# A change to a kernel

A Trainium2 kernel in Tile. Each change is traced through the code before it is run; then its result is given, and at the end why.

## The inputs

From the reference program:

~~~python
D_MODEL = 1024
BATCH = 1
SEQ = 256
DEPTH = 2
RMS_EPS = 1e-6
D_FF = 2816
SSD_WIDTH = D_MODEL
SSD_HEADDIM = 64
SSD_HEADS = SSD_WIDTH // SSD_HEADDIM
SSD_GROUPS = 2
SSD_HPG = SSD_HEADS // SSD_GROUPS
SSD_STATE = 128
SSD_CONV = 5
SSD_CHUNK = 128
SSD_XBC = SSD_WIDTH + 2 * SSD_GROUPS * SSD_STATE
MLA_HEADS = 8
MLA_Q_LORA = D_MODEL // 4
MLA_KV_LORA = D_MODEL // 8
MLA_NOPE = 64
MLA_ROPE = 32
MLA_QK = MLA_NOPE + MLA_ROPE
MLA_V = 64
MLA_WIDTH = MLA_HEADS * MLA_V
ROPE_BASE = 10000.0
ATTN_BLOCK = 128
CONV_WIDTH = D_MODEL // 2
CONV_GROUPS = 8
CONV_K = 3
D_MIX = SSD_WIDTH + MLA_WIDTH + CONV_WIDTH
IN_SIZES = (SSD_WIDTH, SSD_XBC, 2 * SSD_HEADS, MLA_Q_LORA, MLA_KV_LORA, MLA_ROPE, CONV_WIDTH, CONV_WIDTH, CONV_WIDTH)
D_IN = SSD_WIDTH + SSD_XBC + 2 * SSD_HEADS + MLA_Q_LORA + MLA_KV_LORA + MLA_ROPE + 3 * CONV_WIDTH
kernel_name = 'hybrid_ssd_mla_conv_macaron_encoder'
~~~

The reference program's inputs, by name, type and shape:

~~~text
x: float32 [1, 256, 1024]
positions: int32 [1, 256]
ffn1_norm: float32 [2, 1024]
ffn1_w_gate: float32 [2, 1024, 2816]
ffn1_w_up: float32 [2, 1024, 2816]
ffn1_w_down: float32 [2, 2816, 1024]
mix_norm: float32 [2, 1024]
w_in: float32 [2, 1024, 4544]
ssd_conv_w: float32 [2, 5, 1536]
ssd_conv_b: float32 [2, 1536]
ssd_dt_bias: float32 [2, 2, 16]
ssd_a_log: float32 [2, 2, 16]
ssd_d: float32 [2, 16]
ssd_norm: float32 [2, 1024]
mla_q_norm: float32 [2, 256]
mla_w_uq: float32 [2, 256, 768]
mla_kv_norm: float32 [2, 128]
mla_w_ukv: float32 [2, 128, 1024]
mla_q_head_norm: float32 [2, 96]
mla_k_head_norm: float32 [2, 96]
mla_out_norm: float32 [2, 512]
conv_w: float32 [2, 3, 512]
conv_out_norm: float32 [2, 512]
w_out: float32 [2, 2048, 1024]
ffn2_norm: float32 [2, 1024]
ffn2_w_gate: float32 [2, 1024, 2816]
ffn2_w_up: float32 [2, 1024, 2816]
ffn2_w_down: float32 [2, 2816, 1024]
~~~

## The kernel

This version passes the check below. Parts that the changes do not touch are left out, as marked.

~~~python
import math
from contextlib import ExitStack
import concourse.bass as bass
import concourse.tile as tile
from concourse import mybir
from concourse._compat import with_exitstack
from concourse.masks import make_identity
F32 = mybir.dt.float32
F32R = mybir.dt.float32r
I32 = mybir.dt.int32
AF = mybir.ActivationFunctionType
ALU = mybir.AluOpType
AX = mybir.AxisListType
PSUM = bass.MemoryType.PSUM
P = 128
D = 1024
S = 256
NT = S // P
KT = D // P
DEPTH = 2
FF = 2816
EPS = 1e-6
H = 16
HD = 64
NH = 8
QK = 96
HALF = 16
OFF_Z, OFF_XBC, OFF_DT = 0, 1024, 2560
OFF_CH, OFF_CB, OFF_CC = 3008, 3520, 4032
TQ = 448
MAGIC = 12582912.0
BF16 = mybir.dt.bfloat16
AHEAD_DMA, AHEAD_SPLIT = 2, 2
WB, NT2, NT1 = 6, 15, 13
ORDER = [('x', 4), ('c', 0), ('u', 0), ('x', 5), ('x', 1), ('c', 1), ('x', 3), ('x', 0), ('x', 2), ('c', 2), ('c', 3), ('c', 4), ('z', 3), ('c', 5), ('z', 1), ('z', 2)]
SIDE = {'latents': 4, 'cb': 9, 'decays': 6, 'f3': 17, 'qT': 12, 'kT': 13, 'xs0': 18, 'xs1': 22, 'mla': 14, 'mla_b': 1, 'mla_c': 2, 'st': 26, 'mla_out': 23, 'mla_end': 29, 'conv_out': 28, 'conv_end': 30, 'ssd': 18, 'ssd_b': 4, 'end0': 31, 'turn0': 36, 'end1': 40, 'turn1': 42}
POOL_FFN, POOL_MIX = [0, 1, 2, 3, 4, 6], [2, 3, 11, 12, 14, 16, 17, 20, 21, 22, 23, 25, 26, 27, 32, 34, 36, 38, 39, 40, 41, 42, 45, 49]
FREE_FFN, FREE_MIX = [], [4, 5]
GROUP = 2
PRE, GET_N, GET_KT = 4, 1, 7
WARM, X_AT, TURN_AT, RS_GATE, POOL_FIRST, SCALE_ACT = 6, 0, (1, 0), 2, [], [0, 2]
POOL_SUMS = [9, 10, 12]
KC = -0.703952253
KA, KB, KK = 10.0 / (3.0 * KC ** 2), 5.0 / KC ** 4, 0.375 * KC ** 5
@with_exitstack
def trunk(ctx: ExitStack, tc: tile.TileContext, I: dict, out: bass.AP):
    nc = tc.nc
    V, A, T, G = nc.vector, nc.scalar, nc.tensor, nc.gpsimd
    const = ctx.enter_context(tc.tile_pool(name="const", bufs=1))
    par = ctx.enter_context(tc.tile_pool(name="par", bufs=1))
    res = ctx.enter_context(tc.tile_pool(name="res", bufs=1))
    rawp = ctx.enter_context(tc.tile_pool(name="raw", bufs=3))
    whi = ctx.enter_context(tc.tile_pool(name="whi", bufs=WB))
    wlo = ctx.enter_context(tc.tile_pool(name="wlo", bufs=WB))
    t2k = ctx.enter_context(tc.tile_pool(name="t2k", bufs=NT2))
    t1k = ctx.enter_context(tc.tile_pool(name="t1k", bufs=NT1))
    ykp = ctx.enter_context(tc.tile_pool(name="yk", bufs=4))
    b4p = ctx.enter_context(tc.tile_pool(name="b4", bufs=6))
    mixp = ctx.enter_context(tc.tile_pool(name="mix", bufs=1))
    sm = ctx.enter_context(tc.tile_pool(name="sm", bufs=8))
    psp = ctx.enter_context(tc.tile_pool(name="ps", bufs=8, space=PSUM))
    uid = [0]
    def nm(s):
        uid[0] += 1
        return f"{s}{uid[0]}"
    def bank():
        return psp.tile([P, 512], F32, tag="ps", name=nm("ps"))
    def t2():
        return t2k.tile([P, 512], F32, tag="t2", name=nm("t2"))
    def t2r():
        return t2k.tile([P, 512], F32R, tag="t2", name=nm("t2r"))
    def t1():
        return t1k.tile([P, S], F32, tag="t1", name=nm("t1"))
    def small(n, dt=F32):
        if n <= 8:
            return sm.tile([P, 8], dt, tag="s8", name=nm("sm"), bufs=48)[:, :n]
        return sm.tile([P, 64], dt, tag="s64", name=nm("sm"))[:, :n]
    idle = const.tile([P, P], BF16, name="idle")
    V.memset(idle, 0.0)
    pw = bank()
    for _ in range(WARM):
        T.matmul(pw, idle, idle.unsqueeze(1).to_broadcast([P, 4, P]), start=True, stop=True)
    x = res.tile([P, NT, D], F32, name="x")
    def load_x(t):
        for c in range(2):
            cs = slice(c * 512, (c + 1) * 512)
            nc.sync.dma_start(out=x[:, t, cs], in_=I["x"][0, t * P:(t + 1) * P, cs])
    load_x(0)
    ident = const.tile([P, P], F32, name="ident")
    make_identity(nc, ident)
    def tri(name, op, mult):
        t = const.tile([P, P], F32, name=name)
        G.memset(t, 1.0)
        G.affine_select(out=t, in_=t, compare_op=op, fill=0.0, base=0,
                        pattern=[[-mult, P]], channel_multiplier=mult)
        return t
    SL = tri("SL", ALU.is_gt, 1)
    LI = tri("LI", ALU.is_ge, 1)
    SU = tri("SU", ALU.is_gt, -1)
    UI = tri("UI", ALU.is_ge, -1)
    identb = const.tile([P, P], BF16, name="identb")
    A.activation(out=identb, in_=ident, func=AF.Copy)
    neg = const.tile([P, 2, P], BF16, name="neg")
    sel = const.tile([P, 32], BF16, name="sel")
    inv = const.tile([P, HALF], F32, name="inv")
    def derived_constants():
        for d, m in enumerate((UI, LI)):
            behind(V.tensor_scalar(out=neg[:, d, :], in0=m, scalar1=-1.0, scalar2=1e30, op0=ALU.add, op1=ALU.mult), st["recent"])
        s2 = small(32)
        behind(V.tensor_tensor(out=s2, in0=ident[:, 0:32], in1=ident[:, 32:64], op=ALU.add), st["recent"])
        behind(V.tensor_tensor(out=sel, in0=s2, in1=ident[:, 64:96], op=ALU.add), st["recent"])
        for i in range(HALF):
            G.memset(inv[:, i:i + 1], float(10000.0 ** (-i / HALF)))
    def columns(l, name, dma, srcs, width=P):
        rows = t2()[:, :width]
        n = 0
        at = {}
        for key, src in srcs:
            m = src.shape[0]
            behind(dma.dma_start(out=rows[n:n + m, :], in_=src), st["split_pool"])
            at[key] = n
            n += m
        def turn():
            ps = bank()
            T.transpose(ps[:width, :n], rows[:n, :], ident[:n, :n])
            pt = par.tile([width, n], F32, name=f"{name}{l}")
            V.tensor_copy(pt, ps[:width, :n])
            for key, n0 in at.items():
                params[l][key] = lambda i=0, n0=n0: pt[:, n0 + i:n0 + i + 1]
            return pt, at
        return turn
    def chunks(a):
        return a.rearrange("(c p) -> c p", p=P)
    def load_params(l, dma):
# ... lines 135 to 142 left out
        br = par.tile([P, 144], F32, name=f"br{l}")
        o = 0
        for key, src in (("gq", I["mla_q_head_norm"][l, 64:QK]), ("gk", I["mla_k_head_norm"][l, 64:QK]),
                         ("dtb", I["ssd_dt_bias"][l].rearrange("a b -> (a b)")),
                         ("al", I["ssd_a_log"][l].rearrange("a b -> (a b)")), ("d", I["ssd_d"][l])):
            m = src.shape[0]
            behind(dma.dma_start(out=br[:, o:o + m], in_=src.partition_broadcast(P)), st["split_pool"])
            prm[key] = br[:, o:o + m]
            o += m
        def turn():
            pt, at = turn_pt()
            for n0, n1, c in ((at["cw"], at["cw"] + 72, 0.5), (at["mn"], at["mn"] + 8, KK), (at["mx"], at["mx"] + 16, KK)):
                behind(V.tensor_scalar(out=pt[:, n0:n1], in0=pt[:, n0:n1], scalar1=c, scalar2=None, op0=ALU.mult),
                       st["recent"])
            hd, _ = turn_hd()
            behind(V.tensor_scalar(out=hd[:64, 0:1], in0=hd[:64, 0:1], scalar1=float(QK) ** -0.5, scalar2=None,
                                   op0=ALU.mult), st["recent"])
            G.memset(hd[64:QK, :], 1.0)
            behind(V.tensor_scalar(out=prm["gq"], in0=prm["gq"], scalar1=float(QK) ** -0.5, scalar2=None, op0=ALU.mult),
                   st["recent"])
        return turn
    specs = []
    def cols(w, l, c0, n):
        return w[l, :, c0:c0 + n].rearrange("(k p) f -> p k f", p=P)
    def add(ap, shape, units):
        specs.append((ap, shape, units))
    two = [(slice(None), slice(0, P)), (slice(None), slice(P, 256))]
    kk = [(slice(0, 4), slice(None)), (slice(4, 8), slice(None))]
    rr = [(slice(0, 1), slice(None)), (slice(1, 2), slice(None))]
    def rows2(ap):
        add(ap.rearrange("(k p) f -> p k f", p=P), (2, D), rr)
    def spec_ffn(l, n):
        wg, wu, wd = I[f"{n}_w_gate"], I[f"{n}_w_up"], I[f"{n}_w_down"]
        def gu(j):
            add(cols(wg, l, j * 256, 256), (KT, 256), kk if j == 0 else two)
            add(cols(wu, l, j * 256, 256), (KT, 256), kk if j == 0 else two)
        nj = FF // 256
        for j in range(nj):
            gu(j)
            if j > 0:
                rows2(wd[l, (j - 1) * 256:j * 256, :])
        rows2(wd[l, FF - 256:FF, :])
    def spec_mix(l):
        w = I["w_in"]
        for q in range(2):
            add(w[l, q * 512:(q + 1) * 512, OFF_DT:OFF_DT + TQ].rearrange("(k p) f -> p k f", p=P),
                (4, TQ), [(slice(0, 2), slice(None)), (slice(2, 4), slice(None))])
        add(cols(w, l, OFF_Z, 256), (KT, 256), kk)
        for kind, i in ORDER:
            if kind == "x":
                add(cols(w, l, OFF_XBC + i * 256, 256), (KT, 256), two)
            elif kind == "c":
                add(cols(w, l, (OFF_CC, OFF_CH, OFF_CB)[i % 3] + i // 3 * 256, 256), (KT, 256), two)
            elif kind == "z":
                add(cols(w, l, OFF_Z + i * 256, 256), (KT, 256), kk)
            else:
                add(I["mla_w_uq"][l].rearrange("(k p) f -> p k f", p=P), (2, 768), rr)
                add(I["mla_w_ukv"][l].rearrange("(k p) f -> p k f", p=P), (1, 1024),
                    [(slice(0, 1), slice(None))])
        for c in (6, 7, 4, 5, 0, 1, 2, 3):
            rows2(I["w_out"][l, c * 256:(c + 1) * 256, :])
    pool_units, free_units = set(), set()
    for l in range(DEPTH):
        for n in ("ffn1", "mix", "ffn2"):
            first = sum(len(s[2]) for s in specs)
            if n == "mix":
                spec_mix(l)
            else:
                spec_ffn(l, n)
            if not first:
                pool_units.update(POOL_FIRST)
            if first:
                pool_units.update(first + i for i in (POOL_MIX if n == "mix" else POOL_FFN))
                free_units.update(first + i for i in (FREE_MIX if n == "mix" else FREE_FFN))
    raws, units, splits = {}, {}, {}
    st = {"dma": 0, "unit": 0, "use": 0, "pool": pool_units.__contains__, "gate_act": None, "gate_dve": None, "split_pool": None, "recent": None, "turned": None}
    flat = [(c, u) for c, s in enumerate(specs) for u in range(len(s[2]))]
    def issue_dma(c):
        ap, (a, b), _ = specs[c]
        r = rawp.tile([P, 2048], F32, tag="raw", name=nm("raw"))
        v = r[:, :a * b].rearrange("p (a b) -> p a b", b=b)
        raws[c] = v
        if c > 1:
            nc.sync.dma_start(out=v, in_=ap)
            return
        for q in range(2):
            nc.sync.dma_start(out=v[:, q * 4:q * 4 + 4], in_=ap[:, q * 4:q * 4 + 4])
            if c == 0 and q == X_AT:
                load_x(1)
    def issue_split(i):
        c, u = flat[i]
        while st["dma"] <= min(c + AHEAD_DMA, len(specs) - 1):
            issue_dma(st["dma"])
            st["dma"] += 1
        sa, sb = specs[c][2][u]
        src = raws[c][:, sa, sb]
        _, a, b = src.shape
        hi = whi.tile([P, 1024], F32R, tag="whi", name=nm("whi"))[:, :a * b].rearrange("p (a b) -> p a b", b=b)
        lo = wlo.tile([P, 1024], F32R, tag="wlo", name=nm("wlo"))[:, :a * b].rearrange("p (a b) -> p a b", b=b)
        i_hi = A.activation(out=hi, in_=src, func=AF.Copy)
        E = G if st["pool"](i) else V
        i_lo = E.tensor_tensor(out=lo, in0=src, in1=hi.bitcast(F32), op=ALU.subtract)
        if i not in free_units:
            behind(i_hi, st["gate_act"])
            behind(i_lo, st["gate_dve"])
        splits[i] = i_hi
        if E is G:
            st["split_pool"] = i_lo
        units[i] = (hi, lo)
    def behind(ins, gate):
        if gate is not None and ins.ins.engine == gate.ins.engine:
            tc.add_manual_dep(ins.ins, gate.ins.name,
                              mybir.DependencyInfo(mybir.DependencyClass.NoSync, mybir.DependencyReason.DATA),
                              reason="behind the norm")
    params = [{}, {}]
    turn_f1 = columns(0, "f1", nc.scalar, [("f1", chunks(I["ffn1_norm"][0]))])
    def prefetch(n):
        while st["unit"] <= min(st["use"] + n, len(flat)) - 1:
            issue_split(st["unit"])
            st["unit"] += 1
    def next_unit():
        prefetch(1 + AHEAD_SPLIT)
        i = st["use"]
        st["use"] += 1
        return units.pop(i)
    def rsqrt_guess(m, n):
        i1 = small(n, I32)
        y = small(n)
        V.tensor_scalar(out=i1, in0=m.bitcast(I32), scalar1=1, scalar2=None,
                        op0=ALU.logical_shift_right)
        V.tensor_scalar(out=y.bitcast(I32), in0=i1, scalar1=-1.0, scalar2=float(0x5F1FFFF9),
                        op0=ALU.mult, op1=ALU.add)
        u = mul_sq(y, m, n)
        y1 = small(n)
        V.scalar_tensor_tensor(out=y1, in0=u, scalar=2.38924456, in1=y, op0=ALU.subtract, op1=ALU.mult)
        return y1
    def mul_sq(y, m, n):
        u = small(n)
        if n == 1:
            V.scalar_tensor_tensor(out=u, in0=y, scalar=m, in1=y, op0=ALU.mult, op1=ALU.mult)
        else:
            t = small(n)
            V.tensor_tensor(out=t, in0=y, in1=y, op=ALU.mult)
            V.tensor_tensor(out=u, in0=t, in1=m, op=ALU.mult)
        return u
    def rsqrt(m, n):
        y = rsqrt_guess(m, n)
        u = mul_sq(y, m, n)
        w, r = small(n), small(n)
        V.scalar_tensor_tensor(out=w, in0=u, scalar=-KA, in1=u, op0=ALU.add, op1=ALU.mult)
        V.scalar_tensor_tensor(out=r, in0=w, scalar=KB, in1=y, op0=ALU.add, op1=ALU.mult)
        return r
    def mean_rsqrt(ss, n, width):
        m = small(n)
        V.tensor_scalar(out=m, in0=ss, scalar1=1.0 / width, scalar2=EPS, op0=ALU.mult, op1=ALU.add)
        return rsqrt(m, n)
    def pool_stt(out, in0, scalar, in1, op0, op1):
        G.tensor_scalar(out=out, in0=in0, scalar1=scalar, scalar2=None, op0=op0)
        G.tensor_tensor(out=out, in0=out, in1=in1, op=op1)
# ... lines 302 to 306 left out
        V.tensor_scalar(out=e, in0=dm.bitcast(I32), scalar1=23, scalar2=None, op0=ALU.logical_shift_right)
        V.tensor_scalar(out=m, in0=dm.bitcast(I32), scalar1=0x7FFFFF, scalar2=0x3F800000,
                        op0=ALU.bitwise_and, op1=ALU.bitwise_or)
# ... lines 310 to 312 left out
        V.reciprocal(out=rc, in_=rc)
# ... lines 314 to 318 left out
    def artanh_ratio(s_, z_, n, k):
        G.tensor_tensor(out=z_, in0=s_, in1=s_, op=ALU.mult)
        q_ = small(n)
        G.tensor_scalar(out=q_, in0=z_, scalar1=1.0 / (2 * k + 1), scalar2=None, op0=ALU.mult)
        for j in range(k - 1, 0, -1):
            q1 = small(n)
            pool_stt(out=q1, in0=q_, scalar=1.0 / (2 * j + 1), in1=z_, op0=ALU.add, op1=ALU.mult)
            q_ = q1
        w = small(n)
        pool_stt(out=w, in0=q_, scalar=1.0, in1=s_, op0=ALU.add, op1=ALU.mult)
        return w
    def split_evac(hi, lo, ps):
        A.activation(out=hi, in_=ps, func=AF.Copy)
        V.tensor_tensor(out=lo, in0=ps, in1=hi.bitcast(F32), op=ALU.subtract)
    def split_scaled(items):
        for hi, lo, ps, g in items:
            st["turned"] = A.activation(out=hi, in_=ps, func=AF.Copy, scale=g)
        for hi, lo, ps, g in items:
            V.scalar_tensor_tensor(out=lo, in0=ps, scalar=g, in1=hi.bitcast(F32), op0=ALU.mult, op1=ALU.subtract)
    def mm3(o, sh, sl, mh, ml, start, stop):
        T.matmul(o, sh, mh, start=start, stop=False)
        T.matmul(o, sh, ml, start=False, stop=False)
        T.matmul(o, sl, mh, start=False, stop=stop)
    def tsl(t):
        return slice(t * P, (t + 1) * P)
    def new_h():
        return res.tile([P, KT, 2, S], F32R, tag="h", name=nm("h"))
    def inv_rms(t, gate=None):
        ss = small(2)
        junk = t2()
        for c in range(2):
            st["gate_act"] = A.activation(out=junk, in_=x[:, t, c * 512:(c + 1) * 512], func=AF.Square,
                                          accum_out=ss[:, c:c + 1])
            behind(st["gate_act"], gate)
        m0, m = small(1), small(1)
        V.tensor_scalar(out=m0, in0=ss[:, 0:1], scalar1=1.0 / D, scalar2=EPS, op0=ALU.mult, op1=ALU.add)
        V.scalar_tensor_tensor(out=m, in0=ss[:, 1:2], scalar=1.0 / D, in1=m0, op0=ALU.mult, op1=ALU.add)
        return rsqrt(m, 1)
    def turned(h, t, src, gain):
        for q in range(4):
            ps = bank()
            for k in range(2):
                T.transpose(ps[:, tsl(k)], src(q)[:, tsl(k)], ident)
            split_scaled([(h[:, kt, 0, tsl(t)], h[:, kt, 1, tsl(t)], ps[:, tsl(kt % 2)], gain(kt))
                          for kt in (q * 2, q * 2 + 1)])
    class Norm:
        raw = False
        def __init__(self, gain):
            self.gain, self.xn, self.h = gain, {}, None
        def ready(self, t):
            r = inv_rms(t)
            self.xn[t] = [t1() for _ in range(4)]
            for q, xn in enumerate(self.xn[t]):
                src = x[:, t, q * S:(q + 1) * S]
                if q in SCALE_ACT:
                    A.activation(out=xn, in_=src, func=AF.Copy, scale=r)
                else:
                    st["gate_dve"] = V.tensor_scalar(out=xn, in0=src, scalar1=r, scalar2=None, op0=ALU.mult)
        def get(self, t):
            if t in self.xn:
                if self.h is None:
                    self.h = new_h()
                turned(self.h, t, self.xn.pop(t).__getitem__, self.gain)
            return self.h
    class RawNorm:
        raw = True
        def __init__(self, gain):
            self.gain, self.dg, self.h, self.n = gain, [], new_h(), 0
        def get(self, t):
            if t == self.n:
                turned(self.h, t, lambda q: x[:, t, q * S:(q + 1) * S], self.gain)
                self.n += 1
            return self.h
        def rs(self, t):
            r = inv_rms(t, splits[RS_GATE])
            rs, dg = small(1), t1()[:, :P]
            V.tensor_scalar(out=dg, in0=ident, scalar1=r, scalar2=KK, op0=ALU.mult, op1=ALU.mult)
            V.tensor_scalar(out=rs, in0=r, scalar1=KK, scalar2=None, op0=ALU.mult)
            self.dg.append(dg)
            return rs
        def rows(self):
            ps = bank()[:, :S]
            for t in range(NT):
                T.matmul(ps[:, tsl(t)], SL, self.dg[t], start=True, stop=False)
                T.matmul(ps[:, tsl(t)], UI, self.dg[t], start=False, stop=True)
            f = b4p.tile([P, D], F32, tag="b4", name="rows")[:, :S]
            A.activation(out=f, in_=ps, func=AF.Copy)
            return f
    class Store:
        @staticmethod
        def ready(t):
            for c in range(2):
                cs = slice(c * 512, (c + 1) * 512)
                nc.sync.dma_start(out=out[0, tsl(t), cs], in_=x[:, t, cs])
        @staticmethod
        def get(t):
            pass
    def acc_tiles():
        return [[bank() for _ in range(2)] for _ in range(NT)]
    def down(acc, t, yh, yl, w, first):
        wh, wl = w
        for c in range(2):
            cs = slice(c * 512, (c + 1) * 512)
            T.matmul(acc[t][c], yh[:, tsl(t)], wh[:, 0, cs], start=first, stop=False)
            T.matmul(acc[t][c], yh[:, tsl(t)], wl[:, 0, cs], start=False, stop=False)
        for c in range(2):
            cs = slice(c * 512, (c + 1) * 512)
            T.matmul(acc[t][c], yl[:, tsl(t)], wh[:, 0, cs], start=False, stop=False)
    def finish(acc, tail, scale, nxt):
        for t in range(NT):
            todo = [(i, c) for i in range(len(tail)) for c in range(2)]
            if nxt is Store:
                todo.sort(key=lambda ic: ic[1])
            for n, (i, c) in enumerate(todo):
                if t == 1 and n == len(todo) - GET_N:
                    nxt.get(0)
                yh, yl, (wh, wl) = tail[i]
                cs = slice(c * 512, (c + 1) * 512)
                mm3(acc[t][c], yh[:, tsl(t)], yl[:, tsl(t)], wh[:, 0, cs], wl[:, 0, cs], False, i == len(tail) - 1)
                if i == len(tail) - 1:
                    V.scalar_tensor_tensor(out=x[:, t, cs], in0=acc[t][c], scalar=scale, in1=x[:, t, cs],
                                           op0=ALU.mult, op1=ALU.add)
            nxt.ready(t)
            prefetch(PRE)
    def gate_up(pg, pu, a):
        sg = t1()
        behind(A.activation(out=sg, in_=pg, func=AF.Silu), st["turned"])
        V.tensor_tensor(out=a, in0=pu, in1=sg, op=ALU.mult)
    def gate_up_rows(pg, pu, a, r):
        sg = t1()
        A.activation(out=sg, in_=pg, func=AF.Silu, scale=r)
        V.scalar_tensor_tensor(out=a, in0=pu, scalar=r, in1=sg, op0=ALU.mult, op1=ALU.mult)
    def gate_up_cols(pg, pu, a, r):
        g, sg, u = t1(), t1(), t1()
        V.tensor_tensor(out=g, in0=pg, in1=r, op=ALU.mult)
        V.tensor_tensor(out=u, in0=pu, in1=r, op=ALU.mult)
        A.activation(out=sg, in_=g, func=AF.Silu)
        st["recent"] = V.tensor_tensor(out=a, in0=u, in1=sg, op=ALU.mult)
    def ffn(norm, scale, nxt, beside={}):
        nj = FF // 256
        acts = []
        def act_split(src):
            ar = t2r()
            split_evac(ar[:, :S], ar[:, S:], src)
            acts.append((ar[:, :S], ar[:, S:]))
        gu, first, pp = [], [], {}
        for t, i in ((0, 0), (1, 0), (0, 1), (1, 1)) if norm.raw else ((0, 0), (0, 1), (1, 0), (1, 1)):
            h = norm.get(t)
            if t == 0:
                gu.append([next_unit(), next_unit()])
            un = gu[i]
            if norm.raw and (t, i) == (0, 1):
                rs = [norm.rs(q) for q in range(NT)]
            pd = pp[t, i] = bank()[:, :S]
            tokens_mm(pd, h, t, lambda kt: (un[kt // 4][0][:, kt % 4, :], un[kt // 4][1][:, kt % 4, :]),
                      (lambda: norm.get(1)) if t == 0 and i == (0 if norm.raw else 1) else None,
                      0 if norm.raw else GET_KT)
            if i == 1:
                a = t1()
                if norm.raw:
                    gate_up_rows(pp[t, 0], pd, a, rs[t])
                else:
                    gate_up(pp[t, 0], pd, a)
                first.append(a)
        def turn():
            pT = bank()
            for j in range(2):
                for t in range(NT):
                    T.transpose(pT[:, j * S + t * P:j * S + (t + 1) * P], first[t][:, tsl(j)], ident)
            for j in range(2):
                act_split(pT[:, j * S:(j + 1) * S])
        acc = None
        for jj in range(1, nj):
            if jj in beside:
                beside[jj]()
            p = {}
            for which in range(2):
                for s in range(2):
                    wh, wl = next_unit()
                    p[which, s] = bank()[:, :S]
                    for kt in range(KT):
                        mm3(p[which, s], wh[:, kt, :], wl[:, kt, :], h[:, kt, 0, :], h[:, kt, 1, :],
                            kt == 0, kt == KT - 1)
                    if jj == 1 and (which, s) == TURN_AT:
                        turn()
                        factor = norm.rows() if norm.raw else None
            for s in range(2):
                a = t1()
                if norm.raw:
                    gate_up_cols(p[0, s], p[1, s], a, factor)
                else:
                    gate_up(p[0, s], p[1, s], a)
                act_split(a)
            if jj == 1:
                acc = acc_tiles()
            if jj < nj - 1:
                for j in (jj * 2 - 2, jj * 2 - 1):
                    w = next_unit()
                    for t in range(NT):
                        down(acc, t, *acts[j], w, j == 0)
        tail = [(*acts[(nj - 2) * 2 + i], next_unit()) for i in range(4)]
        finish(acc, tail, scale, nxt)
    def tokens_mm(pd, h, t, w, before=None, at=KT - 2):
        for k0 in range(0, KT, GROUP):
            ws = []
            for kt in range(k0, k0 + GROUP):
                if kt == at and before:
                    before()
                wh, wl = w(kt)
                ws.append(wh)
                T.matmul(pd, h[:, kt, 0, tsl(t)], wh, start=kt == 0, stop=False)
                T.matmul(pd, h[:, kt, 0, tsl(t)], wl, start=False, stop=False)
            for kt, wh in enumerate(ws, k0):
                T.matmul(pd, h[:, kt, 1, tsl(t)], wh, start=False, stop=kt == KT - 1)
    cos = const.tile([P, NT, HALF], F32, name="cos")
    sin = const.tile([P, NT, HALF], F32, name="sin")
    def rope_tables():
        posi = const.tile([P, NT], I32, name="posi")
        nc.gpsimd.dma_start(out=posi, in_=I["positions"].rearrange("b (t p) -> p (b t)", p=P))
        pos = const.tile([P, NT], F32, name="pos")
        behind(V.tensor_copy(pos, posi), st["recent"])
        c1, c2 = 6.28125, 0.0019350051879882812
        c3 = 2 * math.pi - c1 - c2
        for t in range(NT):
            ang = small(HALF)
            V.tensor_scalar(out=ang, in0=inv, scalar1=pos[:, t:t + 1], scalar2=None, op0=ALU.mult)
            for dst, turn, shift in ((sin, 0.0, 0.0), (cos, 0.25, math.pi / 2)):
                k0, k = small(HALF), small(HALF)
                V.tensor_scalar(out=k0, in0=ang, scalar1=1.0 / (2 * math.pi), scalar2=turn,
                                op0=ALU.mult, op1=ALU.add)
                V.tensor_scalar(out=k0, in0=k0, scalar1=MAGIC, scalar2=None, op0=ALU.add)
# ... lines 550 to 558 left out
                A.activation(out=dst[:, t, :], in_=r3, func=AF.Sin)
    def transpose_split(srcs, dst, gain):
        for q in range(2):
            ps = bank()
            for k in range(2):
                for t in range(NT):
                    c = (q * 2 + k) * P
                    T.transpose(ps[:, k * S + t * P:k * S + (t + 1) * P], srcs[t][:, c:c + P], ident)
            split_scaled([(dst[:, c, 0, :], dst[:, c, 1, :], ps[:, c % 2 * S:(c % 2 + 1) * S], gain(c))
                          for c in (q * 2, q * 2 + 1)])
    def new_yT():
        return ykp.tile([P, 4, 2, S], F32R, tag="yk", name=nm("yT"))
    def v3(a):
        return a.rearrange("p (t c) -> p t c", t=NT)
    def g3(a):
        return a.rearrange("p (h f) -> p h f", h=8)
    def hb(a):
        return a.unsqueeze(2).to_broadcast([P, 8, 64])
    def mixer(l, norm, nxt):
        prm = params[l]
        def col(key, i=0):
            return prm[key](i)
        S_ = {}
        tq, un = [], []
        def tq_unit(kt):
            if kt // 2 == len(un):
                un.append(next_unit())
            return un[kt // 2][0][:, kt % 2, :], un[kt // 2][1][:, kt % 2, :]
        sz = []
        def z_unit(c, t, before_last=None):
            if t == 0:
                S_["z"] = [next_unit(), next_unit()]
            if len(sz) <= t:
                sz.append(b4p.tile([P, D], F32, tag="b4", name=nm("sz")))
            zu = S_["z"]
            ps = bank()[:, :S]
            tokens_mm(ps, h, t, lambda kt: (zu[kt // 4][0][:, kt % 4, :], zu[kt // 4][1][:, kt % 4, :]),
                      before_last)
            th = t1()
            A.activation(out=th, in_=ps, func=AF.Tanh, scale=0.5)
            V.scalar_tensor_tensor(out=sz[t][:, c * S:(c + 1) * S], in0=th, scalar=1.0, in1=ps, op0=ALU.add, op1=ALU.mult)
        for t in range(NT):
            h = norm.get(t)
            ps = bank()[:, :TQ]
            tokens_mm(ps, h, t, tq_unit)
            tt = t2()[:, :TQ]
            A.activation(out=tt, in_=ps, func=AF.Copy)
            tq.append(tt)
            z_unit(0, t, (lambda: norm.get(1)) if t == 0 else None)
        latT = []
        ssl = small(4)
        ms = small(4)
        for t in range(NT):
            for k, (a, b) in enumerate(((32, 288), (288, 416))):
                sq = t1()[:, :b - a]
                A.activation(out=sq, in_=tq[t][:, a:b], func=AF.Square, accum_out=ssl[:, t * 2 + k:t * 2 + k + 1])
                V.tensor_scalar(out=ms[:, t * 2 + k:t * 2 + k + 1], in0=ssl[:, t * 2 + k:t * 2 + k + 1],
                                scalar1=1.0 / (b - a), scalar2=EPS, op0=ALU.mult, op1=ALU.add)
        rl = rsqrt(ms, 4)
        qln, kln = t2(), t1()
        for t in range(NT):
            V.tensor_scalar(out=qln[:, t * S:(t + 1) * S], in0=tq[t][:, 32:288], scalar1=rl[:, t * 2:t * 2 + 1],
                            scalar2=KK, op0=ALU.mult, op1=ALU.mult)
            V.tensor_scalar(out=kln[:, tsl(t)], in0=tq[t][:, 288:416], scalar1=rl[:, t * 2 + 1:t * 2 + 2],
                            scalar2=KK, op0=ALU.mult, op1=ALU.mult)
        ea = small(64)[:, :32]
        A.activation(out=ea, in_=prm["al"], func=AF.Exp)
        V.tensor_scalar(out=ea[:, 0:16], in0=ea[:, 0:16], scalar1=-1.0, scalar2=None, op0=ALU.mult)
# ... lines 627 to 630 left out
        V.scalar_tensor_tensor(out=ax, in0=xr, scalar=-1.0, in1=xr, op0=ALU.mult, op1=ALU.max)
        A.activation(out=e, in_=ax, func=AF.Exp, scale=-1.0)
        G.tensor_scalar(out=dd, in0=e, scalar1=2.0, scalar2=None, op0=ALU.add)
        V.reciprocal(out=rc, in_=dd)
# ... lines 635 to 637 left out
        dt = mixp.tile([P, NT, 32], F32, tag="dt", name=nm("dt"))
        pool_stt(out=dt, in0=v3(lg), scalar=2.0, in1=v3(mx), op0=ALU.mult, op1=ALU.add)
        dA = mixp.tile([P, NT, 32], F32, tag="dA", name=nm("dA"))
        G.tensor_tensor(out=dA, in0=dt, in1=ea.unsqueeze(1).to_broadcast([P, NT, 32]), op=ALU.mult)
        chan = {}
        def xbc_unit(ct):
            wh, wl = next_unit()
            ps = bank()[:, :S]
            for kt in range(KT):
                mm3(ps, wh[:, kt, :], wl[:, kt, :], h[:, kt, 0, :], h[:, kt, 1, :], kt == 0, kt == KT - 1)
            ac = t1()
            st["gate_act"] = A.activation(out=ac, in_=ps, func=AF.Identity, scale=col("cw", 24 + ct), bias=col("cb", ct))
            for k in (0, 1, 3, 4):
                sh = k - 2
                o0, o1 = max(0, -sh), S - max(0, sh)
                st["gate_dve"] = V.scalar_tensor_tensor(
                    out=ac[:, o0:o1], in0=ps[:, o0 + sh:o1 + sh], scalar=col("cw", k * 12 + ct),
                    in1=ac[:, o0:o1], op0=ALU.mult, op1=ALU.add)
            th = t1()
            A.activation(out=th, in_=ac, func=AF.Tanh)
            V.scalar_tensor_tensor(out=th, in0=th, scalar=1.0, in1=ac, op0=ALU.add, op1=ALU.mult)
            chan[ct] = th
        def decays():
            psd = bank()
            pF = psd[:, 0:96].rearrange("p (t c) -> p t c", t=NT)
            T.matmul(pF[:, :, 0:16], UI, dA[:, :, 0:16], start=True, stop=True)
            T.matmul(pF[:, :, 16:32], SU, dA[:, :, 16:32], start=True, stop=True)
            T.matmul(psd[:, 32:48], SL, dA[:, 0, 0:16], start=True, stop=True)
            T.matmul(psd[:, 80:96], LI, dA[:, 0, 16:32], start=True, stop=True)
            dec = S_["dec"] = mixp.tile([P, 64], F32, tag="dec", name=nm("dec"))
            A.activation(out=dec[:, 0:32], in_=psd[:, 32:64], func=AF.Exp)
            A.activation(out=dec[:, 32:64], in_=psd[:, 64:96], func=AF.Exp, scale=-1.0)
            pF = pF[:, :, 0:32]
            nF = S_["nF"] = mixp.tile([P, NT, 32], F32, tag="nF", name=nm("nF"))
            V.scalar_tensor_tensor(out=nF, in0=pF, scalar=-1.0, in1=v3(log_pos(dt.rearrange("p t c -> p (t c)"), 64)),
                                   op0=ALU.mult, op1=ALU.add)
            F3 = S_["F3"] = mixp.tile([P, NT, 96], BF16, tag="F3", name=nm("F3"))
# ... lines 675 to 680 left out
        def f3_transpose():
            ps = psp.tile([P, 1024], BF16, tag="ps", name=nm("psb"))
            for t in range(NT):
                T.transpose(ps[:96, tsl(t)], S_["F3"][:, t, :], identb)
            F3T = mixp.tile([96, S], BF16, tag="F3T", name=nm("F3T"))
            A.activation(out=F3T, in_=ps[:96, :S], func=AF.Copy)
            S_["F3T"] = F3T
        def latents():
            for c in range(3):
                ps = bank()[:, :S]
                for t in range(NT):
                    src = qln[:, t * S + c * P:t * S + (c + 1) * P] if c < 2 else kln[:, tsl(t)]
                    T.transpose(ps[:, tsl(t)], src, ident)
                r = t2r()
                split_scaled([(r[:, :S], r[:, S:], ps, col("qn", c))])
                latT.append((r[:, :S], r[:, S:]))
        def cb_products():
            psc, psb = bank(), bank()
            for g in range(2):
                for t in range(NT):
                    q = (g * 2 + t) * P
                    T.matmul(psc[:, q:q + P], chan[8 + g][:, tsl(t)], chan[10 + g][:, tsl(t)], start=True, stop=True)
                    T.transpose(psb[:, q:q + P], chan[8 + g][:, tsl(t)], ident)
            S_["cb"], S_["Bn"] = t2(), t2()
            A.activation(out=S_["cb"], in_=psc, func=AF.Copy)
            A.activation(out=S_["Bn"], in_=psb, func=AF.Copy)
        def x_tokens(g):
            for t in range(NT):
                if g == 0:
                    S_["xs", t] = b4p.tile([P, D], F32, tag="b4", name=nm("xs"))
                ps = bank()
                for k in range(4):
                    T.transpose(ps[:, tsl(k)], chan[g * 4 + k][:, tsl(t)], ident)
                A.activation(out=S_["xs", t][:, g * 512:(g + 1) * 512], in_=ps, func=AF.Copy)
        qk, vv = {}, []
        def mla_project():
# ... lines 717 to 719 left out
            for t in range(NT):
                qt = b4p.tile([P, D], F32, tag="b4", name=nm("q"))[:, :768]
# ... lines 722 to 728 left out
                kt_ = b4p.tile([P, D], F32, tag="b4", name=nm("k"))[:, :768]
# ... lines 730 to 748 left out
            V.tensor_scalar(out=S_["rs"], in0=mean_rsqrt(ssq, 32, QK), scalar1=KK, scalar2=None, op0=ALU.mult)
            for t in range(NT):
                mla_rope(t)
        def rope_gains():
            for key in ("q", "k"):
                g = prm["g" + key]
                tab = S_["tab", key] = mixp.tile([P, 4, NT, HALF], F32, tag="tab" + key, name=nm("tab"))
                for j, (fn, o) in enumerate(((cos, 0), (sin, HALF), (sin, 0), (cos, HALF))):
                    G.tensor_tensor(out=tab[:, j], in0=fn, in1=g[:, o:o + HALF].unsqueeze(1).to_broadcast([P, NT, HALF]), op=ALU.mult)
# ... lines 758 to 773 left out
        def mla_transpose(key):
            hi, lo = qkT[key] = [ykp.tile([P, 4, 512], F32R, tag="yk", name=nm("qkT")) for _ in range(2)]
            for hp in range(4):
                ps = bank()
                for i in range(2):
                    for t in range(NT):
                        T.transpose(ps[:QK, i * S + t * P:i * S + (t + 1) * P], qk[key, t][:, hp * 2 + i, :], ident)
                split_scaled([(hi[:QK, hp, :], lo[:QK, hp, :], ps[:QK, :], prm["cg" + key]())])
        pr_ = {}
        def mla_scores(hh):
            if hh == 0:
                S_["sums"] = mixp.tile([P, NT, NH], F32, tag="sums", name=nm("sums"))
# ... lines 786 to 799 left out
        def mla_turn(hh):
            ps = bank()
            for q in range(4):
                T.transpose(ps[:, tsl(q)], pr_[hh][:, tsl(q)], ident)
            pr_[hh] = t2()
            A.activation(out=pr_[hh], in_=ps, func=AF.Copy)
        def mla_values(hh):
            if hh == 0:
                S_["po"] = [bank() for _ in range(NT)]
            for t in range(NT):
                for kt in range(NT):
                    T.matmul(S_["po"][t][:, hh * 64:(hh + 1) * 64], pr_[hh][:, tsl(t * 2 + kt)],
                             vv[kt][:, hh, :], start=kt == 0, stop=kt == NT - 1)
            del pr_[hh]
# ... lines 814 to 830 left out
        def mla_end():
            yT["mla"] = new_yT()
            transpose_split(S_["on"], yT["mla"], lambda k: col("mn", k))
        un = {}
# ... lines 835 to 866 left out
        def conv_end():
            yT["cv"] = new_yT()
            transpose_split(S_["yn"], yT["cv"], lambda k: col("cn", k))
        o1 = {}
        def ssd_states(t):
            d0, dcol = (0, 0) if t == 0 else (16, 32)
            w = small(16)
            V.tensor_tensor(out=w, in0=dt[:, t, d0:d0 + 16], in1=S_["dec"][:, dcol:dcol + 16], op=ALU.mult)
            S_["xdd"] = []
            for g in range(2):
                xd = t2()
                V.tensor_tensor(out=g3(xd), in0=g3(S_["xs", t][:, g * 512:(g + 1) * 512]), in1=hb(w[:, g * 8:g * 8 + 8]), op=ALU.mult)
                S_["xdd"].append(xd)
        def ssd_states2(t):
            S_["st"] = []
            for g in range(2):
                ps = bank()
                T.matmul(ps, S_["Bn"][:, tsl(g * 2 + t)], S_["xdd"][g], start=True, stop=True)
                stt = t2()
                A.activation(out=stt, in_=ps, func=AF.Copy)
                S_["st"].append(stt)
        def ssd_states3(t):
            t1_ = 1 - t
            ecol = 16 if t == 0 else 48
            o = o1[t1_] = b4p.tile([P, D], F32, tag="b4", name=nm("o1"))
            for g in range(2):
                gs = slice(g * 512, (g + 1) * 512)
                ps = bank()
                T.matmul(ps, chan[10 + g][:, tsl(t1_)], S_["st"][g], start=True, stop=True)
                V.tensor_tensor(out=g3(o[:, gs]), in0=g3(ps), in1=hb(S_["dec"][:, ecol + g * 8:ecol + g * 8 + 8]), op=ALU.mult)
                sk = t2()
                G.tensor_tensor(out=g3(sk), in0=g3(S_["xs", t1_][:, gs]), in1=hb(prm["d"][:, g * 8:g * 8 + 8]), op=ALU.mult)
                V.tensor_tensor(out=o[:, gs], in0=o[:, gs], in1=sk, op=ALU.add)
        Ms = {}
        def ssd_decay(hh):
# ... lines 902 to 908 left out
            E = t2()
# ... lines 910 to 913 left out
            M = t1()
# ... lines 915 to 917 left out
        def ssd_head(hh):
            g, i = hh // 8, hh % 8
            if i == 0:
                S_["py", g] = [bank() for _ in range(NT)]
            M = Ms.pop(hh)
            for t in range(NT):
                T.matmul(S_["py", g][t][:, i * 64:(i + 1) * 64], M[:, tsl(t)], S_["xs", t][:, hh * 64:(hh + 1) * 64],
                         start=True, stop=True)
# ... lines 926 to 930 left out
                V.tensor_tensor(out=o, in0=o, in1=S_["py", g][t], op=ALU.add)
# ... lines 932 to 938 left out
        def ssd_turn(g):
            yT["ssd", g] = new_yT()
            transpose_split(S_["src", g], yT["ssd", g], lambda k: col("sn", g * 4 + k))
        acc = []
        def out_unit(key, k):
            if not acc:
                acc.extend(acc_tiles())
            w = next_unit()
            for t in range(NT):
                down(acc, t, yT[key][:, k, 0, :], yT[key][:, k, 1, :], w, key == "cv" and k == 0)
# ... lines 949 to 960 left out
        def at(i, f, *args):
            side.setdefault(i, []).append(lambda: f(*args))
# ... lines 963 to 997 left out
    def loads():
        later.append(load_params(0, nc.gpsimd))
        turn_f = columns(1, "f1", nc.gpsimd, [("f1", chunks(I["ffn1_norm"][1]))])
        later.append(load_params(1, nc.gpsimd))
        def turn():
            pt, _ = turn_f()
            behind(V.tensor_scalar(out=pt, in0=pt, scalar1=KK, scalar2=None, op0=ALU.mult), st["recent"])
        later.append(turn)
    def setup():
        derived_constants()
        for f in later:
            f()
        rope_tables()
    order = ctx.enter_context(tc.manual_schedule(engines={mybir.EngineType.PE}))
    turn_f1()
    norm = RawNorm(lambda k: params[0]["f1"](k))
# ... lines 1014 to 1016 left out
        norm = nxt
        nxt = Norm(lambda k, l=l: params[l]["f2"](k))
        mixer(l, norm, nxt)
        norm = nxt
# ... lines 1021 to 1026 left out
_INS = ['x', 'positions', 'ffn1_norm', 'ffn1_w_gate', 'ffn1_w_up', 'ffn1_w_down', 'mix_norm', 'w_in',
# ... lines 1028 to 1031 left out
def kernel(**inputs):
# ... lines 1033 to 1037 left out
    for name in _INS:
        a = _np.ascontiguousarray(inputs[name])
        arrays[f"in_{name}"] = a
        aps[name] = nc.dram_tensor(f"in_{name}", a.shape, mybir.dt.from_np(a.dtype), kind="ExternalInput").ap()
    out = nc.dram_tensor("out", (1, S, D), F32, kind="ExternalOutput").ap()
# ... lines 1043 to 1047 left out
~~~

## The check

Each version is built for the chip and then run in the instruction-level simulator with its race detector on. The run must end, and the outputs must be finite and agree with the reference within bounds. A version can fail by a data race, a semaphore race, a deadlock, NaN or inf, wrong values, a read of memory that it has not written, or a refusal by the build. The simulator fills memory that was never written with NaN and refuses most reads of bytes that still belong to an earlier tile. Tile gives a tile its slot at its first write; tiles of one tag take their slots in the order in which the code first writes them, while other ready work may be reordered; a deadlock over slots is found when the kernel is built. The race detector takes semaphore waits and drains, with what follows from them, as order. Queue order serves between TensorE's matmuls and transposes, except in the row-tile case below; on another engine it does not order a compute instruction's write after an earlier compute instruction's read, whatever the distance. It also counts as data races, when nothing orders them, two engines on one PSUM bank and 32-partition quadrant, reads included; two matmuls from different row tiles of one tiling mode into one bank and quadrant; and two Pool instructions in which different Q7 cores both read or both write the same 16 partitions, the cores being counted from each operand's start partition. A wait on an engine's compute instruction covers its earlier compute instructions. Most reads of SBUF or PSUM bytes last written under another tensor's name are refused, padding included.

## Change 1, to the kernel above

~~~diff
--- before.py
+++ after.py
@@ -32,13 +32,15 @@
 BF16 = mybir.dt.bfloat16
 AHEAD_DMA, AHEAD_SPLIT = 2, 2
 WB, NT2, NT1 = 6, 15, 13
+GROUPS = [(f, 512) for f in range(0, 2560, 512)] + [(2560, 256)]
 ORDER = [('x', 4), ('c', 0), ('u', 0), ('x', 5), ('x', 1), ('c', 1), ('x', 3), ('x', 0), ('x', 2), ('c', 2), ('c', 3), ('c', 4), ('z', 3), ('c', 5), ('z', 1), ('z', 2)]
 SIDE = {'latents': 4, 'cb': 9, 'decays': 6, 'f3': 17, 'qT': 12, 'kT': 13, 'xs0': 18, 'xs1': 22, 'mla': 14, 'mla_b': 1, 'mla_c': 2, 'st': 26, 'mla_out': 23, 'mla_end': 29, 'conv_out': 28, 'conv_end': 30, 'ssd': 18, 'ssd_b': 4, 'end0': 31, 'turn0': 36, 'end1': 40, 'turn1': 42}
 POOL_FFN, POOL_MIX = [0, 1, 2, 3, 4, 6], [2, 3, 11, 12, 14, 16, 17, 20, 21, 22, 23, 25, 26, 27, 32, 34, 36, 38, 39, 40, 41, 42, 45, 49]
 FREE_FFN, FREE_MIX = [], [4, 5]
 GROUP = 2
 PRE, GET_N, GET_KT = 4, 1, 7
-WARM, X_AT, TURN_AT, RS_GATE, POOL_FIRST, SCALE_ACT = 6, 0, (1, 0), 2, [], [0, 2]
+TURN_J, TAIL = 2, 6
+WARM, X_AT, RS_GATE, POOL_FIRST, SCALE_ACT = 6, 0, 2, [], [0, 2]
 POOL_SUMS = [9, 10, 12]
 KC = -0.703952253
 KA, KB, KK = 10.0 / (3.0 * KC ** 2), 5.0 / KC ** 4, 0.375 * KC ** 5
@@ -169,19 +171,26 @@
     two = [(slice(None), slice(0, P)), (slice(None), slice(P, 256))]
     kk = [(slice(0, 4), slice(None)), (slice(4, 8), slice(None))]
     rr = [(slice(0, 1), slice(None)), (slice(1, 2), slice(None))]
+    rr2 = [(slice(0, 2), slice(None)), (slice(2, 4), slice(None))]
     def rows2(ap):
         add(ap.rearrange("(k p) f -> p k f", p=P), (2, D), rr)
     def spec_ffn(l, n):
         wg, wu, wd = I[f"{n}_w_gate"], I[f"{n}_w_up"], I[f"{n}_w_down"]
-        def gu(j):
-            add(cols(wg, l, j * 256, 256), (KT, 256), kk if j == 0 else two)
-            add(cols(wu, l, j * 256, 256), (KT, 256), kk if j == 0 else two)
-        nj = FF // 256
-        for j in range(nj):
-            gu(j)
-            if j > 0:
-                rows2(wd[l, (j - 1) * 256:j * 256, :])
-        rows2(wd[l, FF - 256:FF, :])
+        def gu(f0, n):
+            for w in (wg, wu):
+                if n == 512:
+                    for q in range(2):
+                        add(w[l, q * 512:(q + 1) * 512, f0:f0 + n].rearrange("(k p) f -> p k f", p=P), (4, n), rr2)
+                else:
+                    add(cols(w, l, f0, n), (KT, n), kk)
+        for i, (f0, n) in enumerate(GROUPS):
+            gu(f0, n)
+            if i > 0:
+                p0, pn = GROUPS[i - 1]
+                for f in range(p0, p0 + pn, 256):
+                    rows2(wd[l, f:f + 256, :])
+        for f in range(f0, f0 + n, 256):
+            rows2(wd[l, f:f + 256, :])
     def spec_mix(l):
         w = I["w_in"]
         for q in range(2):
@@ -226,7 +235,7 @@
             nc.sync.dma_start(out=v, in_=ap)
             return
         for q in range(2):
-            nc.sync.dma_start(out=v[:, q * 4:q * 4 + 4], in_=ap[:, q * 4:q * 4 + 4])
+            nc.sync.dma_start(out=v[:, q * a // 2:(q + 1) * a // 2], in_=ap[:, q * a // 2:(q + 1) * a // 2])
             if c == 0 and q == X_AT:
                 load_x(1)
     def issue_split(i):
@@ -383,7 +392,7 @@
     class RawNorm:
         raw = True
         def __init__(self, gain):
-            self.gain, self.dg, self.h, self.n = gain, [], new_h(), 0
+            self.gain, self.h, self.n = gain, new_h(), 0
         def get(self, t):
             if t == self.n:
                 turned(self.h, t, lambda q: x[:, t, q * S:(q + 1) * S], self.gain)
@@ -391,19 +400,9 @@
             return self.h
         def rs(self, t):
             r = inv_rms(t, splits[RS_GATE])
-            rs, dg = small(1), t1()[:, :P]
-            V.tensor_scalar(out=dg, in0=ident, scalar1=r, scalar2=KK, op0=ALU.mult, op1=ALU.mult)
+            rs = small(1)
             V.tensor_scalar(out=rs, in0=r, scalar1=KK, scalar2=None, op0=ALU.mult)
-            self.dg.append(dg)
             return rs
-        def rows(self):
-            ps = bank()[:, :S]
-            for t in range(NT):
-                T.matmul(ps[:, tsl(t)], SL, self.dg[t], start=True, stop=False)
-                T.matmul(ps[:, tsl(t)], UI, self.dg[t], start=False, stop=True)
-            f = b4p.tile([P, D], F32, tag="b4", name="rows")[:, :S]
-            A.activation(out=f, in_=ps, func=AF.Copy)
-            return f
     class Store:
         @staticmethod
         def ready(t):
@@ -440,83 +439,78 @@
                                            op0=ALU.mult, op1=ALU.add)
             nxt.ready(t)
             prefetch(PRE)
-    def gate_up(pg, pu, a):
-        sg = t1()
-        behind(A.activation(out=sg, in_=pg, func=AF.Silu), st["turned"])
-        V.tensor_tensor(out=a, in0=pu, in1=sg, op=ALU.mult)
-    def gate_up_rows(pg, pu, a, r):
-        sg = t1()
-        A.activation(out=sg, in_=pg, func=AF.Silu, scale=r)
-        V.scalar_tensor_tensor(out=a, in0=pu, scalar=r, in1=sg, op0=ALU.mult, op1=ALU.mult)
-    def gate_up_cols(pg, pu, a, r):
-        g, sg, u = t1(), t1(), t1()
-        V.tensor_tensor(out=g, in0=pg, in1=r, op=ALU.mult)
-        V.tensor_tensor(out=u, in0=pu, in1=r, op=ALU.mult)
-        A.activation(out=sg, in_=g, func=AF.Silu)
-        st["recent"] = V.tensor_tensor(out=a, in0=u, in1=sg, op=ALU.mult)
     def ffn(norm, scale, nxt, beside={}):
-        nj = FF // 256
-        acts = []
-        def act_split(src):
-            ar = t2r()
-            split_evac(ar[:, :S], ar[:, S:], src)
-            acts.append((ar[:, :S], ar[:, S:]))
-        gu, first, pp = [], [], {}
-        for t, i in ((0, 0), (1, 0), (0, 1), (1, 1)) if norm.raw else ((0, 0), (0, 1), (1, 0), (1, 1)):
-            h = norm.get(t)
-            if t == 0:
-                gu.append([next_unit(), next_unit()])
-            un = gu[i]
-            if norm.raw and (t, i) == (0, 1):
-                rs = [norm.rs(q) for q in range(NT)]
-            pd = pp[t, i] = bank()[:, :S]
-            tokens_mm(pd, h, t, lambda kt: (un[kt // 4][0][:, kt % 4, :], un[kt // 4][1][:, kt % 4, :]),
-                      (lambda: norm.get(1)) if t == 0 and i == (0 if norm.raw else 1) else None,
-                      0 if norm.raw else GET_KT)
-            if i == 1:
-                a = t1()
-                if norm.raw:
-                    gate_up_rows(pp[t, 0], pd, a, rs[t])
-                else:
-                    gate_up(pp[t, 0], pd, a)
-                first.append(a)
-        def turn():
-            pT = bank()
-            for j in range(2):
-                for t in range(NT):
-                    T.transpose(pT[:, j * S + t * P:j * S + (t + 1) * P], first[t][:, tsl(j)], ident)
-            for j in range(2):
-                act_split(pT[:, j * S:(j + 1) * S])
-        acc = None
-        for jj in range(1, nj):
-            if jj in beside:
-                beside[jj]()
-            p = {}
-            for which in range(2):
-                for s in range(2):
-                    wh, wl = next_unit()
-                    p[which, s] = bank()[:, :S]
-                    for kt in range(KT):
-                        mm3(p[which, s], wh[:, kt, :], wl[:, kt, :], h[:, kt, 0, :], h[:, kt, 1, :],
-                            kt == 0, kt == KT - 1)
-                    if jj == 1 and (which, s) == TURN_AT:
-                        turn()
-                        factor = norm.rows() if norm.raw else None
-            for s in range(2):
-                a = t1()
-                if norm.raw:
-                    gate_up_cols(p[0, s], p[1, s], a, factor)
-                else:
-                    gate_up(p[0, s], p[1, s], a)
-                act_split(a)
-            if jj == 1:
+        rs = None
+        y, acc = [], []
+        def project(h, ps, n, which):
+            per = 1024 // n
+            for u in range(KT // per):
+                w = held.setdefault(u, None) or next_unit()
+                held[u] = w
+                for t in which:
+                    for k in range(0, per, 2):
+                        for i in (k, k + 1):
+                            kt = u * per + i
+                            T.matmul(ps[t], h[:, kt, 0, tsl(t)], w[0][:, i, :], start=kt == 0, stop=False)
+                            T.matmul(ps[t], h[:, kt, 0, tsl(t)], w[1][:, i, :], start=False, stop=False)
+                        for i in (k, k + 1):
+                            kt = u * per + i
+                            T.matmul(ps[t], h[:, kt, 1, tsl(t)], w[0][:, i, :], start=False, stop=kt == KT - 1)
+        def gated(pg, pu, t, n):
+            sg, a = t2()[:, :n], t2()[:, :n]
+            if norm.raw:
+                A.activation(out=sg, in_=pg, func=AF.Silu, scale=rs[t])
+                st["recent"] = V.scalar_tensor_tensor(out=a, in0=pu, scalar=rs[t], in1=sg, op0=ALU.mult, op1=ALU.mult)
+            else:
+                behind(A.activation(out=sg, in_=pg, func=AF.Silu), st["turned"])
+                V.tensor_tensor(out=a, in0=pu, in1=sg, op=ALU.mult)
+            return a
+        def turn(a, n):
+            for f in range(0, n, 256):
+                ps = bank()
+                for j in range(2):
+                    for t in range(NT):
+                        T.transpose(ps[:, j * S + t * P:j * S + (t + 1) * P], a[t][:, f + j * P:f + (j + 1) * P], ident)
+                hi, lo = t2r(), t2r()
+                split_evac(hi, lo, ps)
+                y.extend((hi[:, j * S:(j + 1) * S], lo[:, j * S:(j + 1) * S]) for j in range(2))
+        done = 0
+        for g, (f0, n) in enumerate(GROUPS):
+            if g in beside:
+                beside[g]()
+            pg, pu = [bank()[:, :n] for _ in range(NT)], None
+            h = norm.get(0)
+            held = {}
+            if g == 0 and not norm.raw:
+                project(h, pg, n, [0])
+                norm.get(1)
+                project(h, pg, n, [1])
+            else:
+                norm.get(1)
+                project(h, pg, n, range(NT))
+            if g == 0 and norm.raw:
+                rs = [norm.rs(t) for t in range(NT)]
+            pu = [bank()[:, :n] for _ in range(NT)]
+            held = {}
+            project(h, pu, n, range(NT))
+            a = [gated(pg[t], pu[t], t, n) for t in range(NT)]
+            if g == 0:
+                turn(a, n)
                 acc = acc_tiles()
-            if jj < nj - 1:
-                for j in (jj * 2 - 2, jj * 2 - 1):
+            else:
+                last = g == len(GROUPS) - 1
+                n_before = GROUPS[g - 1][1] // P
+                keep = TAIL - n // P if last else 0
+                for j in range(n_before - keep):
+                    if j == TURN_J:
+                        turn(a, n)
                     w = next_unit()
                     for t in range(NT):
-                        down(acc, t, *acts[j], w, j == 0)
-        tail = [(*acts[(nj - 2) * 2 + i], next_unit()) for i in range(4)]
+                        down(acc, t, *y[done], w, done == 0)
+                    done += 1
+                if n_before - keep <= TURN_J:
+                    turn(a, n)
+        tail = [(*y[i], next_unit()) for i in range(done, len(y))]
         finish(acc, tail, scale, nxt)
     def tokens_mm(pd, h, t, w, before=None, at=KT - 2):
         for k0 in range(0, KT, GROUP):
~~~

### Trace

1. Hunks in order.
 - Constants: `GROUPS` is added (five of 512, one of 256), with `TURN_J, TAIL = 2, 6`; `TURN_AT` is gone.
 - `spec_ffn`: a 512 group becomes two (4, 512) specs per matrix with units `rr2`; the last group is one (8, 256) spec with `kk`; down rows follow one group late.
 - `issue_dma`: the halves of specs 0 and 1 use `a // 2`.
 - `RawNorm`: `dg`, `rows` and the `b4` tile go.
 - `gate_up*` removed.
 - `ffn` rewritten: `project`, `gated`, `turn`; tags ps, t2, whi, wlo; the order of `norm.get`, `next_unit` and `norm.rs` changes.

2. Do unit counts and order match? Each 512 group has 2 matrices × 2 specs × 2 units = 8 units; five give 40, the last group gives 4, and down rows give 22, total 66. The old list was 11 × 4 + 22 = 66, so later phases start at the same index. `project` with n = 512 has `per` = 2 and takes 4 units; with n = 256 it has `per` = 4 and takes 2. Group 1 consumes 4 gate, 4 up, then 4 down units of group 0, as listed. In group 5, `keep` = 6 − 2 = 4, so the loop runs zero trips and `turn(a, n)` runs after it; `done` = 16, `len(y)` = 22, and the tail takes 6 units. The count closes.

3. Shapes. `hi` is 1024 wide, viewed as (2, 512) or (4, 256); `w[0][:, i, :]` with i below `per` stays inside. A 512-wide fp32 output fills one 2 KiB bank, the limit the Trainium skill's PSUM page gives. For `issue_dma`, a = 4 gives 0:2 and 2:4. Legal.

4. Arithmetic. Output rows are now tokens, so `scale=rs[t]` is a per-partition [P,1] operand, and KK is in `rs`. `held.setdefault(u, None) or next_unit()` gives None the first time and a nonempty tuple the second. In `turn`, column f + j·128 of `a[t]` lands at ps column j·256 + t·128, so `y` runs in feature order, which `down` pairs with weight rows. `start` is set once per bank: `kt == 0` on the hi product, and `done == 0` for each acc bank. Correct.

5. Are there enough PSUM banks? From group 1: acc 4, pg 2, pu 2, which is 8. The transposes of `turn` need a bank, released by `gated`, which reads pg and pu after matmuls that come earlier in PE order. In group 2, pu can wait for the `split_evac` of an earlier turn, which needs only t2 slots. No cycle.

6. t2 slots, 15. At `gated`: 4 of the previous `y`, 4 of sg and a, and perhaps a few parameter rows not yet turned. At `turn`, downs 0 and 1 have released two of `y`, and 4 new are needed. Even with 5 row tiles: 2 + 5 + 4 + 4 = 15. Fits; the keys of `beside` are not printed and are not guessed at.

7. Does the six-unit tail block the six whi slots? Taking the last tail unit issues splits two beyond it. Those two wait for tail units 0 and 1, which are released by t = 1 matmuls of `finish`. Those matmuls depend on none of the waiting splits; `nxt.ready(0)` needs only acc and x; `nxt.get(0)` stands at n = 11, after tail units 0 to 4 are done. New splits after `ready(0)` wait for its `gate_act`, which does not need them. No cycle. In group 0 of a non-raw ffn, 4 held plus 2 prefetched is 6. Fits.

8. Who writes x before the raw norm reads it? Before the first ffn there is only `load_x(0)`, which writes `x[:, 0, :]`. The second half is written by `if c == 0 and q == X_AT: load_x(1)` inside `issue_dma(0)`. That is reached only through `issue_split`, from `prefetch`, from `next_unit` or `finish`.

9. First ffn, g = 0, `norm.raw` true. `bank()` twice writes nothing. `h = norm.get(0)`: n = 0, `turned` transposes `x[:, 0, ...]`, n becomes 1. Then the else branch: `norm.get(1)` finds t == n and issues `T.transpose(ps[:, tsl(k)], src(q)[:, tsl(k)], ident)` with src `x[:, 1, q * S:(q + 1) * S]`, for four q. Only after it does `project(h, pg, n, range(NT))` call `next_unit()`, `prefetch(3)`, `issue_split(0)`, `issue_dma(0)` and `load_x(1)`.

10. Was a prefetch made earlier? The printed order before the ffn is `turn_f1()`, then `norm = RawNorm(...)`; `columns`, `RawNorm.__init__` and `new_h` prefetch nothing. Three lines are left out before `norm = nxt`; the loop over l, the making of `nxt` and the `ffn` call must stand there, which leaves no evident room for a prefetch, though they are unseen. A `beside[0]` of `loads` or `setup` would not prefetch either.

11. How did the earlier code order this? For (0, 0) it ran `norm.get(0)`, then `gu.append([next_unit(), next_unit()])`, which traced `load_x(1)`; `norm.get(1)` came later as `before` in `tokens_mm`. The rewrite drops that order.

12. Could Tile move the load ahead? Dependencies follow program order of accesses: a transpose traced before the DMA is an earlier reader, so the DMA into `x[:, 1, :]` becomes a write after read and waits for the transposes. It is not a race, and the order is the wrong way round. PE is under `manual_schedule`, in code order too. So the eight transposes for t = 1 read bytes of x that nothing has written, NaN in the simulator, and `h` for tokens 128 to 255 is spoiled.

13. Remaining: `rs` runs after `project`, so `inv_rms(1)` reads x after `load_x(1)`, and `splits[2]` exists. Later phases have x written. These close.

14. Weighing: slots, banks and counts hold. The one fault is certain on every schedule: `norm.get(1)` reads `x[:, 1, :]` before `load_x(1)` is issued. It is first met as a read of never-written memory; NaN in what follows is its consequence. The forecast is that read.

Verdict before the run: it reads memory that it has not written, or goes out of bounds (chance of passing: 6 in 100).

### Result

The version produced NaN or inf.

~~~text
NonfiniteError: ps11_169 has 16384 nan elements, 100%
~~~

## Trying a fix

Step 9 found this fault. `ps11` is the first bank of `norm.get(1)`; the 16384 NaN elements are one 128 by 128 transpose of unwritten `x[:, 1, :]`. A repair must trace `load_x(1)` first; the existing split `project` branch does so and keeps the grouping.

~~~diff
--- before.py
+++ after.py
@@ -482,5 +482,5 @@
             h = norm.get(0)
             held = {}
-            if g == 0 and not norm.raw:
+            if g == 0:
                 project(h, pg, n, [0])
                 norm.get(1)
~~~

For the raw norm, `project(h, pg, n, [0])` now takes units 0 to 3 and traces `load_x(1)` before `norm.get(1)` reads x. It needs only token tile 0 of `h`. Four held units plus two prefetched ones fill the six `whi` and `wlo` slots exactly, and the second projection releases them. The unit order is unchanged. Reaching the simulator shows that the old slots closed; the remaining risk is a hidden later fault in unseen side work. Chance of passing: 88 in 100.

The patched version passed the check.

The pass confirms that splitting group 0 of the raw ffn by token tile cures the fault; the patched version was not run on a chip. It gives up taking each gate unit of that group for both tiles in turn: four units are now held until the second `project`. Calling `ps11` the first bank of `norm.get(1)` is only likely, since the count passes over left-out lines. No other printed place shows the same slip.

## Why change 1 failed

The deciding rule is the code's program order together with the check's NaN fill: a transpose traced ahead of the load reads what nothing has written. The old code called `next_unit()` twice between `norm.get(0)` and `norm.get(1)`, which protected it. A chip would be harmed too (not run): tokens 128 to 255 would be projected from stale SBUF contents.

The trace in hindsight. The cause was reached, in steps 8 to 12, with step 9 deciding.

Step 14 is false in "It is first met as a read of never-written memory" and "The forecast is that read", and so is the verdict's kind of failure: the read was not refused, and the message reports NaN in a bank. Its clause "NaN in what follows is its consequence" holds.

Step 10 rested on three left-out lines. The result supports it: any earlier prefetch would have named `raw`, `whi` and `wlo` tiles and raised the bank's number.

The patched version keeps the bank and slot counts of steps 5 to 7, and its raw group 0 now holds the 4 + 2 units that step 7 counted for the non-raw one, so the pass supports those counts. No second fault was named.

To carry over. When a loop is rewritten, list the side effects hidden in its helper calls, such as a load issued inside the weight prefetch, and check that each still comes before the first read of what it loads.
